# A change to a kernel

A Trainium2 kernel in Tile. Each change is traced through the code before it is run; then its result is given, and at the end why.

## The inputs

From the reference program:

~~~python
D_MODEL = 1024
BATCH = 1
SEQ = 1024
DEPTH = 1
DA_HEADS = 4
DA_QK_DIM = 64
DA_V_DIM = 2 * DA_QK_DIM
DA_QK_WIDTH = DA_HEADS * 2 * DA_QK_DIM
DA_WIDTH = DA_HEADS * DA_V_DIM
DN_HEADS = 4
DN_K_DIM = 128
DN_V_DIM = 128
DN_WIDTH = DN_HEADS * DN_V_DIM
DN_QKV_WIDTH = DN_HEADS * (2 * DN_K_DIM + DN_V_DIM)
CONV_WIDTH = 4
CHUNK = 64
MIX_WIDTH = DA_WIDTH + DN_WIDTH
D_FF = 4 * D_MODEL
Q_BLOCK = 128
EPS = 1e-6
IN_WIDTH = 2 * DA_QK_WIDTH + DA_WIDTH + DN_QKV_WIDTH + DN_WIDTH + 2 * DN_HEADS
SPLIT_1 = DA_QK_WIDTH
SPLIT_2 = SPLIT_1 + DA_QK_WIDTH
SPLIT_3 = SPLIT_2 + DA_WIDTH
SPLIT_4 = SPLIT_3 + DN_QKV_WIDTH
SPLIT_5 = SPLIT_4 + DN_WIDTH
SPLIT_6 = SPLIT_5 + DN_HEADS
kernel_name = "hymba_diffattn_gdn_sqrelu"
_drawn_inputs = setup_inputs
def setup_inputs(seed: int = 0) -> dict:
    key = jax.random.key(seed)
    ks = jax.random.split(key, 20)
    f32 = jnp.float32
    nrm = lambda k, shape, s: jax.random.normal(k, shape, f32) * s
    dt = jnp.exp(jax.random.uniform(ks[12], (DEPTH, DN_HEADS), f32, math.log(1e-3), math.log(1e-1)))
    return {
        "x": jax.random.normal(ks[0], (BATCH, SEQ, D_MODEL), f32),
        "norm1_w": 1.0 + nrm(ks[1], (DEPTH, D_MODEL), 0.02),
        "w_in": nrm(ks[2], (DEPTH, D_MODEL, IN_WIDTH), D_MODEL ** -0.5),
        "lambda_q1": nrm(ks[3], (DEPTH, DA_QK_DIM), 0.1),
        "lambda_k1": nrm(ks[4], (DEPTH, DA_QK_DIM), 0.1),
        "lambda_q2": nrm(ks[5], (DEPTH, DA_QK_DIM), 0.1),
        "lambda_k2": nrm(ks[6], (DEPTH, DA_QK_DIM), 0.1),
        "q_norm_w": 1.0 + nrm(ks[7], (DEPTH, DA_QK_DIM), 0.02),
        "k_norm_w": 1.0 + nrm(ks[8], (DEPTH, DA_QK_DIM), 0.02),
        "da_out_norm_w": 1.0 + nrm(ks[9], (DEPTH, DA_V_DIM), 0.02),
        "conv_w": nrm(ks[10], (DEPTH, CONV_WIDTH, DN_QKV_WIDTH), CONV_WIDTH ** -0.5),
        "A_log": jnp.log(jax.random.uniform(ks[11], (DEPTH, DN_HEADS), f32, 1.0, 16.0)),
        "dt_bias": dt + jnp.log(-jnp.expm1(-dt)),
        "dn_out_norm_w": 1.0 + nrm(ks[13], (DEPTH, DN_V_DIM), 0.02),
        "w_out": nrm(ks[14], (DEPTH, MIX_WIDTH, D_MODEL), MIX_WIDTH ** -0.5),
        "norm2_w": 1.0 + nrm(ks[15], (DEPTH, D_MODEL), 0.02),
        "w_up": nrm(ks[16], (DEPTH, D_MODEL, D_FF), D_MODEL ** -0.5),
        "w_down": nrm(ks[17], (DEPTH, D_FF, D_MODEL), D_FF ** -0.5),
    }
def setup_inputs(seed=0):
    import zlib
    import numpy as np
    out = dict(_drawn_inputs(seed))
    spreads = {}
    factors = {'lambda_q1': 4.156,
     'lambda_k1': 3.019,
     'lambda_q2': 8.0,
     'q_norm_w': 5.334,
     'k_norm_w': 5.876,
     'da_out_norm_w': 5.063,
     'dn_out_norm_w': 7.342,
     'norm2_w': 3.504}
    for name, (base, spread) in spreads.items():
        noise = np.random.default_rng([zlib.crc32(name.encode()), seed]).standard_normal(out[name].shape)
        drawn = base * np.exp(spread * noise) if base else spread * noise
        out[name] = __import__('jax').numpy.asarray(drawn.astype(out[name].dtype))
    for name, factor in factors.items():
        out[name] = (out[name] * factor).astype(out[name].dtype)
    return out
~~~

## The kernel

This version passes the check below. Parts that the changes do not touch are left out, as marked.

~~~python
import math
from contextlib import ExitStack
import concourse.bass as bass
import concourse.tile as tile
from concourse import mybir
from concourse.masks import make_identity
from concourse._compat import with_exitstack
F32 = mybir.dt.float32
F32R = mybir.dt.float32r
BF16 = mybir.dt.bfloat16
AF = mybir.ActivationFunctionType
ALU = mybir.AluOpType
AX = mybir.AxisListType
PSUM = bass.MemoryType.PSUM
DRAM = bass.MemoryType.DRAM
P = 128
SEQ = 1024
DM = 1024
KB = DM // P
NT = SEQ // P
HEADS = 4
DQK = 64
FF = 4096
EPS = 1e-6
LAM_INIT = 0.8 - 0.6 * math.exp(0.0)
# ... lines 26 to 31 stand in the diff
LOADS = 400.0
STORES = 1200.0
MODES = 400.0
# ... lines 35 to 37 left out
class Task:
    def __init__(self, prio, gen, group):
        self.prio, self.gen, self.group = prio, gen, group
        self.done, self.ready, self.want, self.issued = None, 0.0, None, None
class Interleave:
    HOP = 180.0
    def __init__(self, now):
        self.now = self.t = self.clock = now
        self.free = dict.fromkeys("SVGP", now)
        self.held, self.streams, self.tasks, self.count, self.open = {}, [], [], 0, {}
        self.queues = dict(P=now, G=now)
    def add(self, prio, gen, delay=0.0, res=None):
        self.streams.append([prio, self.count, gen, self.now + delay, res])
        self.count += 1
        self.streams.sort(key=lambda x: x[:2])
    def pe(self, ns):
        self.now += ns
        self.t = self.now
    def task(self, prio, gen, group=None):
        self.count += 1
        x = Task((prio, self.count), gen, group)
        x.ready = self.t + self.HOP
        self.open[group] = self.open.get(group, 0) + 1
        self.tasks.append(x)
        self.go_on(x)
        return x
    def go_on(self, x):
        try:
            x.want = next(x.gen)
        except StopIteration:
            x.done = x.ready
            self.open[x.group] -= 1
            self.tasks.remove(x)
    def at(self, want):
        if want is None:
# ... lines 73 to 126 left out
    def hold(self, res, until=1e12):
        self.held[res] = until
    def leave(self, res):
        self.held[res] = self.t + self.HOP
    def first(self, name):
        both = ("qsc", "rsc") if name == "sc" else [(name, i) for i in range(2)]
        return min(both, key=lambda x: self.held.get(x, 0.0))
    def bank(self, name, at=0.0):
        yield at, [name]
        res = self.first(name)
        self.held[res] = 1e12
# ... lines 138 to 161 left out
def vec(n, extra=0.0):
    return "V", 68.0 + 1.045 * n + extra
# ... lines 164 to 169 left out
def when(f):
    return lambda: -1e12 if f() else None
# ... lines 172 to 178 left out
):
    nc = tc.nc
    V, S, G, T = nc.vector, nc.scalar, nc.gpsimd, nc.tensor
# ... lines 182 to 185 left out
    const = ctx.enter_context(tc.tile_pool(name="const", bufs=1))
# ... lines 187 to 190 left out
    wpool = wctx.enter_context(tc.tile_pool(name="wpool", bufs=1, side="right"))
    whpool = wctx.enter_context(tc.tile_pool(name="whpool", bufs=1, side="right"))
# ... lines 193 to 200 left out
        pool, shape, dt, bufs = FORMS[tag]
# ... lines 202 to 206 left out
    for tag in ("wraw", "wL0", 0, 1, 2, "wL1", "padL", "wH0", "nss", "nr", "nrt", 3, "wH1", "padH"):
        if tag in FORMS:
            ahead[tag] = laid(tag)
        elif tag in range(4):
            smalls.append((wpool, whpool)[tag // 3].tile([P, 32], F32, name=f"small{tag}"))
# ... lines 212 to 247 left out
    def nat(ps, tb, w, c0, c1, k0=0, nk=KB):
# ... lines 249 to 257 left out
    ident = const.tile([P, P], F32, name="ident")
# ... lines 259 to 281 left out
    pj = pctx.enter_context(tc.tile_pool(name="pj", bufs=2, space=PSUM))
    hctx = ctx.enter_context(ExitStack())
    p1ctx = ctx.enter_context(ExitStack())
    ph = hctx.enter_context(tc.tile_pool(name="ph", bufs=2, space=PSUM, side="right"))
# ... lines 286 to 288 left out
    sp = spctx.enter_context(tc.tile_pool(name="sp", bufs=1, reuse_waits="tile"))
    gpctx = ExitStack()
    gp = gpctx.enter_context(tc.tile_pool(name="gp", bufs=1))
# ... lines 292 to 305 left out
    def load_xT(tb, parts=1):
# ... lines 307 to 336 left out
        ps = pool.tile([P, 512], F32, tag=tag, name="ps_z")
# ... lines 338 to 347 left out
        ps = pool.tile([P, 512], F32, tag=tag, name="ps_z")
# ... lines 349 to 359 left out
        ps = pool.tile([P, 512], F32, tag=tag, name="ps_z")
# ... lines 361 to 365 left out
    def z_gate(tb, u, ps, raw=False):
# ... lines 367 to 405 left out
        ps = pm.tile([P, 512], F32, tag="pm", name="ps_r")
# ... lines 407 to 426 left out
    tri = sp.tile([P, P], F32, name="tri")
# ... lines 428 to 430 left out
    G.affine_select(caus_f, caus_f, pattern=[[-1, P]], compare_op=ALU.is_ge, fill=-1.0e30,
                    base=0, channel_multiplier=1)
    G.affine_select(tri, ones, pattern=[[1, P]], compare_op=ALU.is_ge, fill=0.0,
                    base=0, channel_multiplier=-1)
# ... lines 435 to 438 left out
    with tc.manual_schedule(engines={T.engine, V.engine, S.engine, G.engine}):
# ... lines 440 to 483 left out
        parts = z_scale_parts(3)
# ... lines 485 to 502 left out
        for tb in range(3, NT):
            for u in range(2):
                nxt, at = spread_at.get((tb, u), (None, 0))
                z[tb, u] = z_mm(tb, u, *pools[tb], nxt, at)
                if nxt is not None:
                    parts = z_scale_parts(nxt)
                    next(parts)
# ... lines 510 to 512 left out
                    next(parts)
                    if nxt == 5:
                        z_square(7)
                    last = next(parts)
# ... lines 517 to 534 left out
    V.tensor_copy(identb, ident)
    caus = const.tile([P, P], BF16, name="caus")
    V.tensor_copy(caus, caus_f)
    rows = gp.tile([50, P], F32, name="rows")
    nc.sync.dma_start(rows[0:48, :], conv_w[0].rearrange("w (u p) -> (w u) p", p=P))
    for i, wv in ((48, q_norm_w), (49, k_norm_w)):
# ... lines 541 to 551 stand in the diff
        nc.sync.dma_start(lamt[:, i, :], lv.partition_broadcast(P))
    lamp = gp.tile([P, 2, DQK], F32, name="lamp")
    lamv = lamt.rearrange("p (a b) d -> p a b d", b=2)
    V.tensor_tensor(lamp, lamv[:, :, 0, :], lamv[:, :, 1, :], ALU.mult)
    lams = gp.tile([P, 2], F32, name="lams")
    V.tensor_reduce(lams, lamp, axis=AX.X, op=ALU.add)
# ... lines 558 to 566 left out
    v4 = lambda t: t.rearrange("p (c d) -> p c d", d=P)
# ... lines 568 to 599 left out
    ps = ph.tile([P, 512], F32, tag="ph", name="ps_g")
# ... lines 601 to 615 left out
    ND = 6
# ... lines 617 to 619 left out
    right = dict(reuse_waits="tile", side="right")
    left = dict(reuse_waits="tile")
# ... lines 622 to 625 left out
    ae = actx.enter_context(tc.tile_pool(name="ae", bufs=4, **right))
# ... lines 627 to 644 left out
    ssq, rvs, rq = smalls[:3]
# ... lines 646 to 656 left out
    def bc_mask(t):
        return t.unsqueeze(1).broadcast_to([P, 4, P])
    flow = Interleave(BEGIN)
    flow.free.update(BEFORE)
    MK = 512 + P
    used, users = {}, {}
    def take(tag, n):
        yield when(lambda: used.get(tag, 0) < n)
        used[tag] = used.get(tag, 0) + 1
    def drop(tag):
        used[tag] -= 1
    def released(n):
        users[n] -= 1
        if users[n] == 0:
            drop("k2")
    def put(run, n):
        return "P", 480.0, run, n, True, True
    def park_of(h, hf, slot):
        return park_d[h, 4 * hf:4 * hf + 4, :, slot, :]
    tapped, copied, turned_in, dts, dts_at, masked_at, lt, lt_at, W = set(), set(), {}, {}, {}, {}, {}, {}, {}
    grams_in = []
    def convolved(n, r, ps):
        kind, pr = DN_UNITS[n // 4]
        hf = n % 2
# ... lines 681 to 683 left out
        yield when(lambda: hf == 0 and (n < 8 or n - 8 in tapped and n - 7 in tapped) or hf == 1 and n - 1 in copied)
        yield act(512, False, 20.0)
# ... lines 686 to 691 stand in the diff
        S.activation(y, cp[:, 3 + b:3 + b + 512], AF.Copy, scale=pv[:, 36 + u:37 + u])
        for wi in (2, 1, 0):
            yield vec(512, 60)
            V.scalar_tensor_tensor(y, cp[:, wi + b:wi + b + 512], pv[:, 12 * wi + u:12 * wi + u + 1],
                                   y, ALU.mult, ALU.add)
        tapped.add(n)
        if kind == 1:
            yield from take("cth", 2)
# ... lines 700 to 702 left out
            yield from take("k2", 3)
# ... lines 704 to 707 left out
            drop("cth")
        else:
            yield when(lambda: len(dts_at) == 8)
            yield from take("k2", 3)
# ... lines 712 to 715 left out
        drop("cy")
        users[n] = (3, 3, 1)[(1, 0, 2).index(kind)]
        if kind < 2:
            flow.task(2, parked(n, h, hf, 3 * (1 - kind), o), "dn")
            grams_in.append((n, h, hf, o, flow.t))
        if kind == 0:
            flow.task(2, squared(n, h, hf, o), "dn")
        else:
            flow.task(2, token_major(n, h, hf, kind, o), "dn")
    def parked(n, h, hf, slot, o):
        yield put(512, 512)
# ... lines 727 to 732 stand in the diff
        t = ta("kt", 2)
        V.transpose(t, o)
        yield None
        released(n)
        dst = park_of(h, hf, slot).rearrange("c p d -> (c p) d")
        for a in range(4):
            s = slice(32 * a, 32 * a + 32)
            yield put(128, 512)
            nc.sync.dma_start(dst[:, s].rearrange("(b s) r -> s b r", s=32),
                              t[s].rearrange("s (b r) -> s b r", r=32))
        yield None
        drop("kt")
    def squared(n, h, hf, o):
        yield from take("sq", 1)
        yield act(512, False, 20.0)
        sq = ta("sq", 1)
        S.activation(sq, o, AF.Square)
        yield from take("kt", 2)
# ... lines 751 to 754 left out
        drop("sq")
        released(n)
        yield vec(512)
        m = 16 * (2 * h + hf)
        V.tensor_reduce(part[:, m:m + 16], t.rearrange("p (b i) -> p b i", i=32), axis=AX.X, op=ALU.add)
# ... lines 760 to 770 stand in the diff
            nc.sync.dma_start(v4(k2), park_of(h, hf, 0).rearrange("c p d -> p c d"))
            yield None
            krs[h, hf] = k2
    def grams():
        for m in range(16):
            def at():
# ... lines 777 to 783 stand in the diff
            flow.hold(r)
            l = o if n < 8 else krs[h, hf]
# ... lines 786 to 791 left out
            flow.task(1, (lower if n < 8 else crossed)(n, h, hf, r, ps), "dn")
            state["grams"] = m + 1
    def lower(n, h, hf, r, ps):
# ... lines 795 to 797 left out
        V.tensor_tensor(L, ps, dts[h, hf], ALU.mult)
        used["lw"] = used.get("lw", 0) + 1
        flow.leave(r)
        lt[h, hf] = L
        released(n)
        flow.task(3, masked(h, hf), "dn")
        for b in range(4):
            bs = slice(32 * b, 32 * b + 32)
            p0 = 32 * b + 8 * h + 4 * hf
            yield put(128, 128)
            nc.sync.dma_start(fsx_d[p0:p0 + 4, :].rearrange("c (j i) -> j c i", i=32), v4(L[bs, :])[:, :, bs])
# ... lines 809 to 817 stand in the diff
        yield from take("qk", 2)
        yield vec(512)
        qk = ta("qk", 2)
        V.tensor_tensor(qk, ps, dts[h, hf], ALU.mult)
        flow.leave(r)
        released(n)
        drop("kr")
        yield put(512, 512)
# ... lines 826 to 835 stand in the diff
        for h in range(HEADS):
            for hf in range(2):
                yield from take("row", 2)
                i = cidx(h, 4 * hf)
                yield "G", 590.0, 2048, P, False, True
                row = ta("row", 2)
                nc.gpsimd.dma_start(row, cg_d[i:i + 4, :].rearrange("i t -> (i t)").partition_broadcast(P))
                flow.task(1, decayed(h, hf, row, flow.landed + flow.HOP), "dn")
    def decayed(h, hf, row, at):
        yield at
        i = cidx(h, 4 * hf)
        dt = dts[h, hf] = dtms[h][:, 512 * hf:512 * hf + 512]
# ... lines 848 to 853 left out
        drop("row")
        dts_at[h, hf] = flow.t + flow.HOP
    def inverted():
        yield when(lambda: state["fsx"] == 8)
        yield load(4096)
        nc.sync.dma_start(fx, fsx_d)
        yield vec(32)
        V.tensor_scalar(skx, fx[:, ::33], 4.0 * EPS, None, ALU.add)
        yield vec(32, 200)
        V.reciprocal(rx, skx)
        yield vec(32)
        V.tensor_tensor(bpx, rx, betax, ALU.mult)
        flow.task(2, columns(), "dn")
        fxv = fx.rearrange("p (j i) -> p j i", i=32)
        fgv = fg.rearrange("p (r c) -> p r c", c=32)
        yield vec(1024)
        V.tensor_tensor(fxv, fxv, bpx.unsqueeze(2).broadcast_to([P, 32, 32]), ALU.mult)
        for j in range(31):
            m = 31 - j
            yield "V", 2 * vec(m * (j + 1))[1]
            tv = ft[:, :m * (j + 1)].rearrange("p (m c) -> p m c", m=m)
            V.tensor_tensor(tv, fxv[:, j, j + 1:32].unsqueeze(2).broadcast_to([P, m, j + 1]),
                            fgv[:, j, 0:j + 1].unsqueeze(1).broadcast_to([P, m, j + 1]), ALU.mult)
            V.tensor_tensor(fgv[:, j + 1:32, 0:j + 1], fgv[:, j + 1:32, 0:j + 1], tv, ALU.subtract)
        yield put(4096, P)
        nc.sync.dma_start(fsg_d, fg)
        yield None
        state["inv"] = True
    def columns():
# ... lines 883 to 887 left out
        G.tensor_tensor(vsc, sk, poshalf, ALU.pow)
# ... lines 889 to 894 left out
        for hf in range(2):
# ... lines 896 to 902 left out
    def summed_queries(r, ps):
        yield vec(P)
        V.tensor_copy(qs.rearrange("t (b x) -> t x b", b=4), ps[0:32, 0:P].rearrange("t (x b) -> t x b", b=4))
        flow.leave(r)
# ... lines 907 to 915 left out
        G.tensor_tensor(rq, t, neghalf, ALU.pow)
        state["rq"] = True
    def filled(h, hf, z):
        yield when(lambda: state["inv"])
        yield from take(f"gb{h}", 1)
        for b in range(4):
# ... lines 922 to 924 left out
            nc.sync.dma_start(v4(gbs[h][bs, :])[:, :, bs], fsg_d[p0:p0 + 4, :].rearrange("c (r k) -> r c k", k=32))
        yield from take("lw", 10)
        yield vec(512, 25)
        z[h] = sp.tile([P, 512], F32, tag="lw", name="W", bufs=10)
        V.transpose(z[h], gbs[h])
    def lower_part(h, r, ps, pb):
        yield from take("pb", 2)
        yield vec(384)
        pb[h] = pbs[h % 2]
        V.tensor_tensor(v4(pb[h])[:, :, 0:96], v4(ps)[:, :, 0:96], bc_mask(blk)[:, :, 0:96], ALU.mult)
        flow.leave(r)
    def horner_step(h, r, ps, z, m):
        zv, pv4 = v4(z[h])[0:m, :, P - m:P], v4(ps)[0:m, :, 0:m]
# ... lines 938 to 943 left out
        flow.leave(r)
    def weighted_inverse(h, hf, z):
        yield vec(512)
        V.tensor_tensor(v4(z[h]), v4(z[h]), bc_col(cols4(vsc, h, hf)), ALU.mult)
        yield None
        W[h, hf] = z[h]
        state["W"] += 1
    both_pb = ah.tile([P, 1024], F32, tag="vt", name="pb")
    pbs = [both_pb[:, 512 * i:512 * i + 512] for i in range(2)]
    def side_work():
        turn = [0]
        def ph_bank():
            turn[0] += 1
            return "ph", turn[0] % 2
# ... lines 958 to 971 stand in the diff
        T.matmul(ps[0:32, 0:P], sel, part, start=True, stop=True)
        flow.hold(r)
        flow.pe(fp32(P))
        flow.task(1, summed_queries(r, ps), "dn")
        for hs, hf in (((0, 1), 0), ((2, 3), 0), ((0, 1), 1), ((2, 3), 1)):
# ... lines 977 to 979 left out
            for h in hs:
                r = ph_bank()
                yield lambda: known(t[h], lambda: lt_at.get((h, hf))), r
                ps = ph.tile([P, 512], F32, tag="ph", name="ps_p")
# ... lines 984 to 986 left out
                flow.hold(r)
                flow.pe(4 * fp32(96))
                drop(f"gb{h}")
                drop("lw")
                t[h] = flow.task(1, lower_part(h, r, ps, pb))
            for m in (96, 64, 32):
                for h in hs:
                    r = ph_bank()
                    yield t[h], r
                    ps = ph.tile([P, 512], F32, tag="ph", name="ps_h")
# ... lines 997 to 999 left out
                    flow.hold(r)
                    flow.pe(4 * fp32(m))
                    if m == 32:
                        drop("pb")
# ... lines 1004 to 1007 left out
        yield when(lambda: state["W"] == 8), None
        state["horner"] = True
    def dn_units():
        for i in range(ND):
            state["begun"] = i
            job = jobs[i]
            for x in range(4):
# ... lines 1015 to 1018 left out
                yield piece_ready(job, 0), r
                flow.hold(r)
                wh, wl = job["w"]
                ps = pj.tile([P, 512], F32, tag="pj", name="ps_dn")
                for k in range(KB):
# ... lines 1024 to 1027 left out
                    if k < KB - 1:
                        yield piece_ready(job, (k + 1) // 2), None
                flow.task(2, convolved(4 * i + x, r, ps), "dn")
        state["dn"] = True
    def proj_units():
        yield from dn_units()
        yield from da_units()
    def held_until(key, gen):
        yield when(lambda: state[key]), None
        yield from gen()
    def opened():
        nonlocal pA, pB, sb, ap, sr, sd, px, qsc, mk
        yield when(lambda: state["dn"] and state["grams"] == 16 and state["rq"] and not flow.open["dn"])
# ... lines 1041 to 1044 left out
        pB = s2ctx.enter_context(tc.tile_pool(name="pB", bufs=1, space=PSUM, **left))
# ... lines 1046 to 1048 left out
        sd = sdctx.enter_context(tc.tile_pool(name="sd", bufs=1, **right))
        mk = ap.tile([P, MK], BF16, name="mk")
        pools["ap"], pools["ah"] = ap, ah
        state["open"] = True
# ... lines 1053 to 1055 left out
        yield when(lambda: state["horner"])
        hctx.close()
        px = qctx.enter_context(tc.tile_pool(name="px", bufs=1, space=PSUM, **right))
        qsc = scctx.enter_context(tc.tile_pool(name="qsc", bufs=1, space=PSUM, **right))
# ... lines 1060 to 1073 stand in the diff
        yield vec(n)
        t = pool.tile([P, n], F32, tag=tag, name=tag, bufs=bufs) if pool else laid(tag)
        V.tensor_scalar(t, ss, scale, EPS, ALU.mult, ALU.add)
        yield powr(n)
        G.tensor_tensor(o, t, neghalf[:, :n], ALU.pow)
    pieces, jobs, landings, rounds, runs = [], [dict(make=None, n=4, ready=[0.0] * 4, w=first_unit)], [], [0], []
    def plan(gate, srcs, make, first=False):
        job = dict(gate=gate, make=make, n=len(srcs), ready=[])
        jobs.append(job)
        pieces.extend(srcs)
        runs.extend([(512, 512) if first else (2048, P)] * len(srcs))
        return job
    def plan_unit(gate, src, k0=0, nk=KB):
        width = src.shape[-1]
        st = nk // 4
        def make(job):
            job["w"] = [staged(t)[:, :nk * width].rearrange("p (k c) -> p k c", k=nk) for t in ("wH", "wL")]
            return [[w[:, k:k + st, :] for w in job["w"]] for k in range(0, nk, st)]
        return plan(gate, [src[:, k0 + k:k0 + k + st, :] for k in range(0, nk, st)], make)
    def piece_ready(job, q):
        return lambda: job["ready"][q] if len(job["ready"]) > q else None
    def weight_loads():
        yield BEGIN + 9000.0
        for i, src in enumerate(pieces):
            yield when(lambda i=i: rounds[0] > i - 2)
            t = laid("wraw")[:, :512].rearrange("p (k c) -> p k c", k=src.shape[1])
# ... lines 1100 to 1109 stand in the diff
                yield act(512, )
                S.copy(hi, raw)
                yield vec(512)
                V.tensor_tensor(lo, raw, hi.bitcast(F32), ALU.subtract)
                job["ready"].append(flow.t + flow.HOP)
                i += 1
                rounds[0] = i
    def scan():
        St, pks = {}, {}
        yield when(lambda: state["open"] and state["W"] >= 4), None
# ... lines 1120 to 1133 left out
        def solved(c, y4, taken):
            yield act(512)
            S.copy(y4, psA)
            if c < NT - 1:
# ... lines 1138 to 1143 left out
        def weighted(c, w4):
            yield vec(512)
            V.tensor_tensor(v4(w4), v4(psA), bc_col(kds[:, c::8]), ALU.mult)
        def updated(c):
            yield when(lambda: state["o1"] >= c)
# ... lines 1149 to 1158 left out
        for c in range(NT):
# ... lines 1160 to 1169 left out
            if c > 1:
                yield when(lambda: state["o2"] >= c - 1), None
            if c == 4:
                yield when(lambda: state["W"] == 8), None
            for h in range(HEADS):
                T.matmul(PA[h], W[h, c // 4][:, (c % 4) * P:(c % 4 + 1) * P], rr[h], start=True, stop=True)
# ... lines 1176 to 1178 left out
            if c < NT - 1:
# ... lines 1180 to 1182 left out
            if c + 1 < NT:
                loads = flow.task(2, chunk_loads(c + 1))
            yield t if c < NT - 1 else y_at, None
            Sold = dict(St)
            for h in range(HEADS):
                yy[h] = y4[:, h * P:(h + 1) * P]
                if c < NT - 1:
                    T.matmul(PA[h], pk[:, h, 1, :], w4[:, h * P:(h + 1) * P], start=True, stop=True)
            if c < NT - 1:
                flow.pe(4 * fp32(P))
                t = flow.task(0, updated(c))
# ... lines 1194 to 1200 stand in the diff
            yield when(lambda: state["o2"] >= c)
            for h in range(HEADS):
# ... lines 1203 to 1205 left out
        def gate_load():
            yield when(lambda: state["gates"] >= c)
            zg[0] = sb.tile([P, 512], F32, tag="zgt", name="zgt", bufs=1)
# ... lines 1209 to 1214 stand in the diff
            o1 = pB.tile([P, 512], F32, tag="pB", name="ps_o1")
            for h in range(HEADS):
                T.matmul(o1[:, h * P:(h + 1) * P], pkb[h][:, 0, :], Sold[h], start=True, stop=True)
            flow.hold("pB")
            flow.pe(4 * fp32(P))
            def decayed():
                yield vec(512)
                V.tensor_tensor(v4(oc), v4(o1), bc_col(eg[:, c::8]), ALU.mult)
                flow.leave("pB")
            t = flow.task(1, decayed())
            state["o1"] += 1
            yield t, "pB"
        else:
            state["o1"] += 1
        yield y_at, "pB"
        o2 = pB.tile([P, 512], F32, tag="pB", name="ps_o2")
        for h in range(HEADS):
            T.matmul(o2[:, h * P:(h + 1) * P], pkb[h][:, 1, :], yy[h], start=True, stop=True)
        flow.hold("pB")
        flow.pe(4 * fp32(P))
        state["o2"] += 1
        def finished():
            if c > 0:
                yield vec(512)
                V.tensor_tensor(oc, oc, o2, ALU.add)
            else:
                yield act(512)
                S.copy(oc, o2)
            flow.leave("pB")
            if c > 0:
                yield ends[c - 1]
            so = sb.tile([P, 4], F32, tag="so", name="so", bufs=2)
            osq = sb.tile([P, P], F32, tag="osq", name="osq", bufs=1)
            for h in range(HEADS):
                i = cidx(h, c)
                yield act(P, True)
                S.activation(osq, oc[:, h * P:(h + 1) * P], AF.Square, scale=rq[:, i:i + 1], accum_out=so[:, h:h + 1])
            f = sb.tile([P, 4], F32, tag="of", name="of", bufs=2)
            yield from root(f, so, 1.0 / P, sb, "oft", 4)
            yield vec(4)
            V.tensor_tensor(f, f, rq[:, c::8], ALU.mult)
            yield gates
# ... lines 1257 to 1261 left out
            yield vec(512, 25)
            V.transpose(oc, zgt)
# ... lines 1264 to 1269 stand in the diff
                mp = ctx.enter_context(tc.tile_pool(name="mp", bufs=1, **left))
                pools["mp"] = mp
                for tb in tiles:
                    accs[tb] = row_tile("acc")
                pools["a2"] = bctx.enter_context(tc.tile_pool(name="a2", bufs=1, **left))
                pools["be"] = bctx.enter_context(tc.tile_pool(name="be", bufs=2, **left))
                pools["rsc"] = scctx.enter_context(tc.tile_pool(name="rsc", bufs=1, space=PSUM, **right))
                state["scan"] = True
        ends[c] = flow.task(3, finished())
# ... lines 1279 to 1281 left out
    def x_loads():
        yield when(lambda: state["scan"])
# ... lines 1284 to 1288 left out
    accs, over = {}, set()
# ... lines 1290 to 1292 left out
    state.update(bank=1)
    def exp_first():
        yield when(lambda: state["open"])
# ... lines 1296 to 1299 left out
    parts, roots_at, kept_at = {}, {}, {}
# ... lines 1301 to 1303 left out
    def chain(kind, h):
# ... lines 1305 to 1309 left out
        V.transpose(pT, parts.pop((kind, h))[0])
# ... lines 1311 to 1331 left out
        yield from root(rr, rs, 1.0 / DQK, sr, "rt", 16, 2)
# ... lines 1333 to 1342 left out
    def stored_half(kind, h, hf, a):
        yield store(2048)
        nc.gpsimd.dma_start(qk_d[4 * kind + h][:, 512 * hf:512 * hf + 512], a)
        yield None
# ... lines 1347 to 1354 stand in the diff
        a = sd.tile([P, 512], F32, tag="a", name="qk", bufs=3)
        S.activation(a, ps, AF.Copy, scale=qw if kind == 0 else kw)
        flow.task(1, stored_half(kind, h, hf, a), "sd")
        yield act(512)
        S.activation(ps, ps, AF.Square)
        yield vec(512, 25)
        tq = sd.tile([P, 512], F32, tag="tq", name="tq", bufs=1)
        V.transpose(tq, ps)
        flow.leave(r)
        yield vec(512)
        part = parts.setdefault((kind, h), [None, 0])
        if part[0] is None:
            part[0] = small("part")
        V.tensor_reduce(part[0][:, 16 * hf:16 * hf + 16], tq.rearrange("p (b i) -> p b i", i=32), axis=AX.X, op=ALU.add)
        part[1] += 1
        if part[1] == 2:
            flow.task(1, chain(kind, h), "att")
    def v_row(tb, r, ps):
        yield when(lambda: state["rows"] < 3)
        state["rows"] += 1
# ... lines 1375 to 1377 left out
        flow.leave(r)
# ... lines 1379 to 1381 left out
        state["rows"] -= 1
        v_kept.add(tb)
    v_kept = set()
    state.update(chains=0)
    def da_units():
        i = ND
        def taken():
            state["units"] += 2
        def spent(n):
            flow.pe(3 * n * fp32r(512))
        for kind, g in STEPS:
            state["begun"] = i
            if kind == 2:
                ja, jb = jobs[i], jobs[i + 1]
                for j in range(0, NT, 2):
                    rs = [turn_bank() for _ in range(2)]
                    ps = []
                    for half in range(2):
                        job = (ja, jb)[half]
                        wh, wl = job["w"] if job["ready"] else (None, None)
                        for x in range(2):
                            tb = j + x
                            sl = slice(tb * P, (tb + 1) * P)
                            yield piece_ready(job, 0), rs[x] if half == 0 else None
                            if half == 0:
                                flow.hold(rs[x])
                                ps.append(pj.tile([P, 512], F32, tag="pj", name="ps_v"))
                            wh, wl = job["w"]
# ... lines 1410 to 1424 left out
            job = jobs[i]
# ... lines 1426 to 1449 left out
        aw = dctx.enter_context(tc.tile_pool(name="aw", bufs=1, **right))
        w2b0.append(aw.tile([P, DM], F32, name="w2b0"))
        pools["ax"] = dctx.enter_context(tc.tile_pool(name="ax", bufs=1, **right))
# ... lines 1453 to 1459 left out
    state.update(w2b0=False)
# ... lines 1461 to 1519 left out
    def scores():
        asked, group, holders, joins = [0], [], ([], []), set()
        def open_unit(u):
# ... lines 1523 to 1533 left out
            for m in range(2):
                asked[0] += 1
                later = state["scan"] and asked[0] % 3 == 0
                pe.append((pools["be"] if later else ae).tile([P, SEQ], F32, tag="pexp", name="pexp"))
# ... lines 1538 to 1602 left out
        def fits(u, at, second=False):
# ... lines 1604 to 1617 left out
        def free(*names):
# ... lines 1619 to 1695 left out
                at = ap.tile([P, 512], F32, tag="at", name="at", bufs=2)
# ... lines 1697 to 1749 left out
    tiles = list(reversed(range(NT)))
    landed, hns, rows_of, rows_got, loads = {}, {}, {}, {}, []
    stored = {}
    state.update(rows_due=0)
# ... lines 1754 to 1782 left out
    def turn_last():
# ... lines 1784 to 1806 left out
        pools["tp"] = tp = tpctx.enter_context(tc.tile_pool(name="tp", bufs=1, **left))
        for i in range(3):
            T_ops.append([tp.tile([P, 4, 512], F32R, tag=f"T{i}{x}", name=f"T{i}{x}") for x in "hl"])
        pools["uz"] = tpctx.enter_context(tc.tile_pool(name="uz", bufs=1, **left))
        pools["te"] = te = tctx.enter_context(tc.tile_pool(name="te", bufs=1, **left))
# ... lines 1812 to 1822 left out
    state.update(closing=False, w2b=False)
    def outproj():
# ... lines 1825 to 1847 left out
        def norm2(tb, pos, after):
# ... lines 1849 to 1866 left out
            yield from root(r, ss[:, 0:1], 1.0 / DM, None, "nrt", 1)
# ... lines 1868 to 1871 left out
            if early:
                flow.open["w2b0"] -= 1
# ... lines 1874 to 1876 left out
        for n in range(2):
            state["begun"] = NJ + n
            for tb in tiles:
                yield lambda: landed.get((tb, 4)), None
                yield from half(jobs[NJ + n], 1, n, tb)
        state["begun"] = NJ + 2
        todo = [(n, i) for n in range(2) for i in range(NT)]
        left0, last = NT, 0
        flow.add(6, up_first())
        flow.add(4.5, backs())
        def fits(n, i):
            t = landed.get((tiles[i], 0))
            return t is not None and t <= flow.now and len(jobs[NJ + 2 + n]["ready"]) == 4 and jobs[NJ + 2 + n]["ready"][3] <= flow.now + 2000 and (n == 0 or (0, i) not in todo) and (
                n == 0 or i < 4 or state["free"])
        while todo:
            todo.sort(key=lambda x: (x[0] == last, x))
            j = next((j for j, (n, i) in enumerate(todo) if fits(n, i)), None)
            if j is None:
                yield flow.now + 50, None
                continue
# ... lines 1897 to 1902 stand in the diff
                    state["first"] = True
            else:
                flow.task(2, norm2(tiles[i], i, t), "n2")
        yield when(lambda: len(normed2) == NT and not flow.open["n2"] and not flow.open["pf"]), None
# ... lines 1907 to 1912 left out
    normed_at, held_back, banks, normed2, raws, kept, u, ups = {}, [], {}, set(), [], {}, {}, {}
    raws_at = []
    k1, k2, tok1, tok2 = slice(0, 4), slice(4, 8), slice(512, 1024), slice(0, 512)
    state.update(back=0)
# ... lines 1917 to 1919 left out
    def turn_a(hn, d):
# ... lines 1921 to 1924 left out
        for i in range(2):
            r = yield from flow.bank("px")
            ps = bank_tile(px, r, "ps_tr")
            for j in range(4):
                T.transpose(ps[:, j * P:(j + 1) * P], hn[i][:, j * P:(j + 1) * P], ident)
            flow.pe(4 * TR)
            def taken(i=i, r=r, ps=ps):
# ... lines 1932 to 1939 left out
                flow.leave(r)
                if i == 1:
                    normed_at[d] = flow.t + flow.HOP
            ts.append(flow.task(1, taken()))
# ... lines 1944 to 2007 left out
    def plan_first(gate, g):
        srcs = [w_up_v[:, ks, 512 * g + p * P:512 * g + p * P + P] for ks in (k1, k2) for p in range(2)]
        def make(job):
            ops = []
            for tag in ("wH", ("wL", "wH")[g]):
                o = staged(tag)[:, :2048].rearrange("p (a k c) -> p a k c", a=2, k=4)
                ops.append((o[:, 0], o[:, 1]))
            job["w"] = ops
            return [[x[:, :, p * P:p * P + P] for x in o] for o in ops for p in range(2)]
        return plan(gate, srcs, make, True)
# ... lines 2018 to 2026 left out
    def up_first():
        yield when(lambda: state["free"] and len([d for d in normed_at if d < 4]) == 4), None
        yield max(normed_at[d] for d in range(4)), None
        for g in range(2):
            job = jobs[NJ + 4 + g]
            for i in range(2):
# ... lines 2033 to 2038 left out
                else:
                    yield when(lambda: len(normed_at) == NT), None
                    bank = banks["Z"] = [bank_tile(px, ("px", p), f"Z{p}") for p in range(2)]
                for p in range(2):
                    yield piece_ready(job, 2 * i + p), None
                    for k in prod_up(bank[p], job["w"][i], p, H_OPS[i + 1], True, i == 1):
# ... lines 2045 to 2047 left out
                    if (g, i, p) == (0, 1, 0):
                        state["second"] = True
                    elif (g, i, p) == (0, 1, 1):
                        flow.task(3, read_first())
    state.update(second=False)
# ... lines 2053 to 2065 left out
    def act2(t, src=None):
        S.activation(t, t if src is None else src, AF.Relu)
        S.activation(t, t, AF.Square)
    for i, (kind, pr) in enumerate(DN_UNITS[1:]):
        plan_unit(lambda i=i: state["begun"] >= i, w_units[4 + 2 * kind + pr])
    NJ = ND
    for kind, g in STEPS:
        for k0 in (0, 4) if kind == 2 else (0,):
            gate = lambda i=NJ: state["begun"] >= i - 1
# ... lines 2075 to 2077 left out
                plan_unit(gate, w_units[2 * kind + g])
            NJ += 1
# ... lines 2080 to 2086 stand in the diff
    flow.add(3.5, held_until("px", values))
# ... lines 2088 to 2100 stand in the diff
    flow.task(1, query_loads(), "att")
    flow.task(2, head_loads(0, "ap", lambda: 4 in roots_at, lambda: True), "att")
    flow.task(3, head_loads(1, "ah", lambda: 5 in roots_at, lambda: True), "att")
    flow.task(2, head_loads(2, "ap", lambda: 6 in roots_at and state["started"] >= NT, lambda: state["valued"] >= NT),
              "att")
    flow.task(2, head_loads(3, "ah", lambda: 7 in roots_at and state["started"] >= 2 * NT,
                            lambda: state["valued"] >= 2 * NT), "att")
    with tc.manual_schedule(engines={T.engine, V.engine, S.engine, G.engine, nc.sync.engine}):
# ... lines 2109 to 2115 left out
    octx.enter_context(tc.tile_pool(name="pad", bufs=1, **right)).tile([P, 40], F32, name="pad")
# ... lines 2117 to 2131 left out
    w = {0: dict(zip("abcd", raws))}
# ... lines 2133 to 2166 left out
    def held(stage, tbs=range(4)):
# ... lines 2168 to 2231 left out
    todo = [(0, 7), (1, 5), (0, 4)]
# ... lines 2233 to 2295 left out
    def down(kg, wd, i, flip, n, out, start, stop):
# ... lines 2297 to 2299 left out
        def leave(t):
            tb = t + (4 if half == 0 else 0)
            o = accs[tb][:, ns]
            V.tensor_tensor(o, o, bank[t], ALU.add)
            if kg == NK - 1 and i in (2, 3, 7, 4):
                nc.sync.dma_start(out2[tb * P:(tb + 1) * P, ns], o)
# ... lines 2306 to 2337 left out
    pools["uc"] = tpctx.enter_context(tc.tile_pool(name="uc", bufs=1, **left))
    urs.append(pools["uc"].tile([P, 4, 512], F32, name="ur3"))
# ... lines 2340 to 2373 left out
def _laid_out(_np, inputs):
# ... lines 2375 to 2378 left out
    units = w_in[:, :, :3072].reshape(P, KB, 12, 256).transpose(2, 0, 1, 3)
    units = _np.concatenate([units[:4], units[6:]])
# ... lines 2381 to 2384 left out
    return dict(inputs, x_cols=x_cols, w1_cols=w1_cols, w_z=w_z, w_units=units, w_v=w_v, w_halves=halves)
def kernel(**inputs):
# ... lines 2387 to 2394 left out
    for name in _INS:
        a = _np.ascontiguousarray(inputs[name])
        arrays[f"in_{name}_dram"] = a
        args.append(nc.dram_tensor(f"in_{name}_dram", a.shape, _mybir.dt.from_np(a.dtype), kind="ExternalInput").ap())
    for i, (shape, dtype) in enumerate(_OUTS):
        dt = _mybir.dt.from_np(_np.dtype(dtype))
        args.append(nc.dram_tensor(f"out_{i}_dram", shape, dt, kind="ExternalOutput").ap())
# ... lines 2402 to 2406 left out
~~~

## The check

Each version is built for the chip and then run in the instruction-level simulator with its race detector on. The run must end, and the outputs must be finite and agree with the reference within bounds. A version can fail by a data race, a semaphore race, a deadlock, NaN or inf, wrong values, a read of memory that it has not written, or a refusal by the build. The simulator fills memory that was never written with NaN and refuses most reads of bytes that still belong to an earlier tile. Tile gives a tile its slot at its first write; tiles of one tag take their slots in the order in which the code first writes them, while other ready work may be reordered; a deadlock over slots is found when the kernel is built.

## Change 1, to the kernel above

~~~diff
--- before.py
+++ after.py
@@ -26,6 +26,7 @@
 UC = 260
 BEGIN = 57100.0
 BEFORE = dict(S=BEGIN + 6500.0, V=BEGIN + 6500.0, P=BEGIN + 4000.0, G=BEGIN + 7000.0)
+VECTORS_AT = BEGIN + 4200.0
 SUMS_AT = BEGIN + 14000.0
 AHEAD = 3
 RINGS = 1.3
@@ -541,11 +542,7 @@
         for j in range(2):
             nc.sync.dma_start(rows[i:i + 1, j * DQK:(j + 1) * DQK], wv)
     pv = const.tile([P, 50], F32, name="pv")
-    ps = ph.tile([P, 512], F32, tag="ph", name="ps_pv")
-    T.transpose(ps[:, :50], rows, ident[:50, :50])
-    V.tensor_copy(pv, ps[:, :50])
     qw = const.tile([P, 1], F32, name="qw")
-    V.tensor_scalar(qw, pv[:, 48:49], DQK ** -0.5, None, ALU.mult)
     kw = pv[:, 49:50]
     lamt = gp.tile([P, 4, DQK], F32, name="lamt")
     for i, lv in enumerate((lambda_q1, lambda_k1, lambda_q2, lambda_k2)):
@@ -686,6 +683,7 @@
         S.copy(cp[:, 3 + b:3 + b + 512], ps)
         flow.leave(r)
         copied.add(n)
+        yield when(lambda: state["pv"])
         yield from take("cy", 2)
         yield act(512, False, 140.0)
         y = ta("cy", 2)
@@ -727,6 +725,8 @@
         nc.sync.dma_start(park_of(h, hf, slot).rearrange("c p d -> p c d"), v4(o))
         yield None
         released(n)
+        if slot == 0:
+            kept_keys.add((h, hf))
     def token_major(n, h, hf, slot, o):
         yield from take("kt", 2)
         yield vec(512, 25)
@@ -760,11 +760,11 @@
         yield None
         drop("kt")
         state["parts"] += 1
-    krs = {}
+    krs, kept_keys = {}, set()
     def key_loads():
         for m in range(8):
             h, hf = m // 2, m % 2
-            yield when(lambda: state["fsx"] >= 8 - (m == 0))
+            yield when(lambda: state["begun"] >= 1 and (h, hf) in kept_keys)
             yield from take("kr", 2)
             yield ("P", 480.0, 512, 512, False, True)
             k2 = ta("kr", 2)
@@ -777,7 +777,7 @@
                 if len(grams_in) <= m:
                     return None
                 n, h, hf, o, t = grams_in[m]
-                return t if n < 8 or (h, hf) in krs else None
+                return t + 300.0 if n < 8 or (h, hf) in krs else None
             r = "g", m % 4
             yield at, r
             n, h, hf, o, t = grams_in[m]
@@ -809,9 +809,9 @@
         yield None
         state["fsx"] += 1
     def masked(h, hf):
-        yield "G", 1290.0
-        V_ = v4(dts[h, hf])
-        G.tensor_tensor(V_, V_, bc_mask(tri), ALU.mult)
+        yield vec(512)
+        d4 = v4(dts[h, hf])
+        V.tensor_tensor(d4, d4, bc_mask(tri), ALU.mult)
         masked_at[h, hf] = flow.t + flow.HOP
     def crossed(n, h, hf, r, ps):
         yield lambda: masked_at.get((h, hf))
@@ -826,10 +826,17 @@
         nc.sync.dma_start(park_of(h, hf, 4).rearrange("c p d -> p c d"), v4(qk))
         yield None
         drop("qk")
-    def decay_rows(ps):
+    def vectors(r, ps):
+        yield vec(50)
+        V.tensor_copy(pv, ps[:, :50])
+        flow.leave(r)
+        state["pv"] = True
+        yield vec(1)
+        V.tensor_scalar(qw, pv[:, 48:49], DQK ** -0.5, None, ALU.mult)
+    def decay_rows(r, ps):
         yield vec(P)
         V.tensor_copy(cgr, ps[0:32, 0:P])
-        flow.leave(("ph", 0))
+        flow.leave(r)
         yield put(512, 32)
         nc.sync.dma_start(cg_d, cgr)
         yield None
@@ -958,14 +965,20 @@
         def known(*xs):
             ts = [flow.at(x) for x in xs]
             return None if None in ts else max(ts)
-        turn[0] = 1
-        yield SUMS_AT, None
         r = ph_bank()
+        yield VECTORS_AT, r
+        ps = ph.tile([P, 512], F32, tag="ph", name="ps_pv")
+        T.transpose(ps[:, :50], rows, ident[:50, :50])
+        flow.hold(r)
+        flow.pe(TR)
+        flow.task(0, vectors(r, ps), "dn")
+        r = ph_bank()
+        yield SUMS_AT, r
         ps = ph.tile([P, 512], F32, tag="ph", name="ps_r")
         T.transpose(ps[0:32, 0:P], cg[:, 0:32], ident)
         flow.hold(r)
         flow.pe(TR)
-        flow.task(0, decay_rows(ps), "dn")
+        flow.task(0, decay_rows(r, ps), "dn")
         r = ph_bank()
         yield when(lambda: state["parts"] == 8), r
         ps = ph.tile([P, 512], F32, tag="ph", name="ps_s")
@@ -1060,14 +1073,14 @@
         state["px"] = True
     def bank_tile(pool, res, name):
         return pool.tile([P, 512], F32, tag=f"{res[0]}{res[1]}", name=name)
-    state = dict(dn=False, inv=False, horner=False, rq=False, W=0, parts=0, fsx=0, grams=0, open=False, px=False, scan=False, proj=False, attn=False, free=False, out=False, o1=0, o2=0, gates=0, begun=0, units=0,
+    state = dict(done=False, pv=False, dn=False, inv=False, horner=False, rq=False, W=0, parts=0, fsx=0, grams=0, open=False, px=False, scan=False, proj=False, attn=False, free=False, out=False, o1=0, o2=0, gates=0, begun=0, units=0,
                  rows=0, started=0, popped=0, valued=0, first=False, op=0)
     pools, T_ops = {}, []
     tctx, tpctx = ExitStack(), ExitStack()
     HF = (slice(0, 64), slice(64, 128))
     TR = 110.0
     def fp32(n):
-        return max(2.0 * n / 2.4, 106.7) * 2.0 + 5.0
+        return max(2.0 * n / 2.4, 53.3) * 2.0 + 5.0
     def fp32r(n):
         return max(n / 2.4 + 13.3, 112.0)
     def root(o, ss, scale, pool, tag, n, bufs=1):
@@ -1100,10 +1113,13 @@
             yield load(*runs[i], False)
             nc.sync.dma_start(t, src)
             landings.append((t, flow.landed + 500.0))
+    rounding = []
     def weight_rounds():
         i = 0
         for job in jobs[1:]:
             yield when(job["gate"])
+            if job is jobs[-1]:
+                rounding[0].prio = (1, 0)
             for hi, lo in job["make"](job):
                 yield lambda i=i: landings[i][1] if len(landings) > i else None
                 raw = landings[i][0]
@@ -1194,7 +1210,7 @@
             flow.add(1, scan_out(c, Sold, yy, y_at))
             if c < NT - 1:
                 yield t, None
-    ends = {}
+    ends, mixed = {}, set()
     def scan_out(c, Sold, yy, y_at):
         pkb, zg = {}, {}
         def chunk_loads():
@@ -1209,6 +1225,7 @@
             yield load(2048)
             nc.sync.dma_start(zg[0], zg_d[c])
         loads, gates = flow.task(2, chunk_loads()), flow.task(3, gate_load())
+        yield when(lambda: c < 2 or c - 2 in mixed), None
         yield loads, "pB"
         oc = sb.tile([P, 512], F32, tag="oc", name="oc", bufs=2)
         if c > 0:
@@ -1264,6 +1281,9 @@
             state["gates"] += 1
             yield store(2048)
             nc.gpsimd.dma_start(mixn_d[c], oc)
+            if c < NT - 1:
+                yield None
+                mixed.add(c)
             if c == NT - 1:
                 s2ctx.close()
                 spctx.close()
@@ -1347,8 +1367,7 @@
         state["rows"] -= 1
         kept_at[kind, h, hf] = flow.t
     def squares(kind, h, hf, r, ps, first):
-        if first:
-            yield when(lambda: state["open"])
+        yield when(lambda: state["open"])
         yield when(lambda: state["rows"] < 3)
         state["rows"] += 1
         yield act(512)
@@ -1897,6 +1916,7 @@
             n, i = todo.pop(j)
             last = n
             t = yield from half(jobs[NJ + 2 + n], 0, n, tiles[i])
+            state["done"] = not todo
             if n == 0:
                 left0 -= 1
                 if left0 == 0:
@@ -2080,7 +2100,7 @@
     for i, (k0, n) in enumerate(((4, 0), (4, 1), (0, 0), (0, 1))):
         plan_unit(lambda i=i: state["begun"] >= NJ - 1 + i, w_halves[n], k0, 4)
     plan_first(lambda: state["first"], 0)
-    plan_first(lambda: state["second"] and state["out"], 1)
+    plan_first(lambda: state["second"] and state["done"], 1)
     flow.add(0.5, side_work())
     flow.add(1, grams())
     flow.add(0, scan())
@@ -2088,13 +2108,13 @@
     flow.add(3, held_until("px", scores))
     flow.add(4, proj_units())
     flow.task(2, key_loads(), "dn")
-    flow.task(2, inverted(), "dn")
+    flow.task(1, inverted(), "dn")
     flow.task(1, opened())
     flow.add(1.5, turn_last())
     flow.add(5, outproj())
     flow.task(1, exp_first())
     flow.task(4, weight_loads())
-    flow.task(4, weight_rounds())
+    rounding.append(flow.task(4, weight_rounds()))
     flow.task(5, x_loads())
     flow.task(3, mix_loads())
     flow.task(3, feed())
~~~

### Trace

1. Hunks in order.
- `VECTORS_AT = BEGIN + 4200.0`: a model time.
- The `ps_pv` transpose, the `pv` copy and the `qw` scale leave the prologue; tiles `pv`, `qw` stay.
- `convolved`: new gate on `state["pv"]`.
- `parked`: `kept_keys.add((h, hf))` for slot 0 of `park_d`.
- `key_loads`: gate moves from `state["fsx"]` to `begun >= 1` and `kept_keys`; tag `kr`.
- `grams`: ready time plus 300.
- `masked`: the multiply on `dts` with `tri` moves from GpSimd to VectorE.
- New `vectors(r, ps)` writes `pv`, `qw`; `decay_rows` takes `r`.
- `side_work`: a new `ph` tile `ps_pv`; `turn[0] = 1` removed.
- `state` gains `done`, `pv`; `fp32` floor halves.
- `weight_rounds`: priority raised for the last job.
- `scan_out`: gate on `mixed` before tag `oc` (2 slots).
- `squares`: always gated on `state["open"]`.
- `outproj` sets `state["done"]`; the second `plan_first` gate uses it.
- Priorities of `inverted`; `rounding.append`.

2. Is `pv` written before its first read? `vectors` emits `V.tensor_copy(pv, ps[:, :50])` and only then sets `state["pv"] = True`. In `convolved` the gate stands after `copied.add(n)` and before `scale=pv[:, 36 + u:37 + u]` and `pv[:, 12 * wi + u:...]`. For u up to 11 the columns are at most 47, inside the 50 written. The transpose writes `ps[:50 columns]` on all 128 partitions from `rows` [50, 128], fp32, a legal TensorE output; VectorE reads PSUM legally. `rows[0:48]` and rows 48, 49 (two halves of 64) are all loaded in the prologue. The read is traced after the write, so Tile draws the RAW edge.

3. `qw` and `kw`. `state["pv"]` is set one step before `qw` is written. The printed reader is `scale=qw if kind == 0 else kw` in `squares`, now behind `state["open"]`. `opened` waits for `not flow.open["dn"]`, and `vectors` is in group "dn", so it has ended. `state["dn"]` and 16 grams are also required, which need `convolved` past the `pv` gate, so `vectors` was created by then. Closed by the gate in `opened`. Lines 558 to 615 are left out; whether they read `pv` is not printed.

4. Lifetime of `rows`. It lives in `gp`, whose `gpctx` is not entered in `ctx` and is closed by hand. The transpose now reads it at model time 61300, inside the scheduled region. `gpctx.close()` is not among the printed lines; lines 1041 to 1044 in `opened` and lines 617 to 644 are left out. Pools opened at 626 to 644 use `right`, while `gp` is a left pool above `sp`. The deciding line is not printed, so this stays an open risk and not a finding.

5. `ph` slots, `bufs=2`. Before: `ps_pv`, `ps_g` in the prologue, then `ps_r` with `turn` 1→2, r = ("ph", 0). After: `ps_g` first, then `ps_pv` turn 1, r = ("ph", 1); `ps_r` turn 2, r = ("ph", 0); `ps_s` turn 3, r = ("ph", 1). The order of first writes alternates as the model banks do, and the count of tiles is unchanged. `ps_pv` is the second tile if the omitted lines allocate no earlier `ph` tile, and then it needs no release. `ps_r` needs `ps_g` freed, whose readers are traced in the prologue. `ps_s` yields on ("ph", 1), which `vectors` leaves just after emitting its copy, so the freeing read is traced before the next write. No cycle arises. The two live tiles sit in different banks.

6. Does the `pv` gate stall the model? `convolved(0)` copies out of its `pj` bank and leaves r before the gate. `side_work` waits only on time 61300 and a free bank; `vectors` waits only on VectorE. Nothing there depends on `convolved`.

7. `key_loads` against `park_d` slot 0. In `convolved`, slot = `3 * (1 - kind)`: kind 1 gives 0, kind 0 gives 3. `parked` emits the store to `park_of(h, hf, 0)`, yields, then adds (h, hf). The load is traced after that store. Is it ordered? The Trainium skill, DMA: Bandwidth & Descriptors, states that two DMAs on the same queue are not ordered and that the reader must wait on the writer's completion semaphore. Both are traced inside the TileContext, which tracks RAW by access history and emits that wait. The store depends on `o` alone, so the wait on the sync queue cannot close a cycle. `token_major` writes slots 1 and 2 only.

8. Tag `kr`, 2 slots, now taken early. m = 0 → (0,0) and m = 1 → (0,1) are loaded; m = 2 waits in `take("kr", 2)` until `crossed` runs `drop("kr")`, after `V.tensor_tensor(qk, ps, ...)`, which is traced after the gram matmuls that read `krs`. No load is emitted into a held slot, so the sync queue is not blocked by a slot wait on later work. Query units arrive as n = 8, 9 with hf 0, 1; the order m = 0..7 is unchanged by the diff, and the last, m = 7 → (3,1), waits for the drop of m = 5. The `lower` tasks for n < 8 take no `kr`. The tag holds the same 2 slots, only longer; its pool is in omitted lines.

9. `masked` on VectorE. `lower` emits `V.tensor_tensor(L, ps, dts[h, hf], ...)` and then spawns `masked`, so the in-place write follows the unmasked read; `crossed` waits on `masked_at`. Both inputs are SBUF, 128 partitions, starting at partition 0, so the quadrant hang of the Trainium skill, VectorE: DVE Perf Modes, needs different start quadrants and does not apply. The form with a zero-step `bc_mask` gives [128, 4, 128] on both sides. The read-after-write from `decayed` gets Tile's semaphore.

10. Tag `oc`. c = 0, 1 pass the gate. c = 2 waits for 0 in `mixed`, added after the `mixn_d[0]` store that frees the slot. c = 7 needs 5, and 5 < NT − 1, so it is added. Can `finished(c-2)` depend on `scan_out(c)`? It waits on `ends[c-3]` and `gates`; `gate_load(c-2)` needs `state["gates"] >= c-2`, raised by `finished(c-3)`. All point backwards. `scan` waits on `o2 >= c - 1`, a longer delay only.

11. `state["done"]` and the last job. It turns true after the sixteenth `half` in `todo`, so the weights of jobs NJ+2 and NJ+3 have had all their reads traced. The gate also needs `second`, set at (g, i, p) = (0, 1, 0). The new `staged("wH")` tiles for g = 1 may now come earlier than under `out`, while job NJ+4 is read at (0, 1, 1). Slot counts are in the omitted `FORMS`. Those remaining matmuls wait on a piece already rounded, since `weight_rounds` runs jobs in sequence, so they do not wait on the new copy. `rounding[0]` is filled before the last job is reached, because `go_on` stops at the first gate. `(1, 0)` is a valid tuple priority.

12. Weighing. No printed line leads to a failure. The riskiest new access is the late `T.transpose(ps[:, :50], rows, ...)` and the read of `pv` that hangs on it, closed by `yield when(lambda: state["pv"])`; the early `park_d` load is closed by `kept_keys`. Remaining possibilities are a slot deadlock from the shifted timing and the unprinted lifetime of `gp`; neither is shown. The forecast is a pass.

Verdict before the run: it passes the check (chance of passing: 66 in 100).

### Result

The version deadlocked.

~~~text
DeadlockException: Deadlock detected!
Tile tq_2647 (needed by I-2648, InstStreamTranspose from kernel.py::1381) is waiting for a slot of tag 'tq' (without tag= or offset=, a tile's tag is its name) of pool 'sd' (bufs=1); all of that tag's slots are held by tq_2643.
If the tiles on a line above must be live at the same time, raise bufs= for their tag or give some of them another tag.
  line 2422, in kernel: with _tile.TileContext(nc, schedule_with_timeline_sim=True) as tc:
~~~

## Trying a fix

The message says that I-2648, a VectorE transpose, needs a slot for `tq_2647` while `tq_2643` holds the only slot of tag `tq` in pool `sd`. In `squares`, `V.transpose(tq, ps)` and the `V.tensor_reduce` that last reads `tq` stand in separate steps, with `yield vec(512)` between them. `state["rows"] < 3` lets several tasks in. Change 1 gates every `squares` on `state["open"]`, so halves in different banks likely resume together. One task's transpose can then be placed ahead of another's reduce. VectorE keeps that order: the transpose waits for a reduce queued behind it. A repair can admit one `tq` at a time, from before its transpose until its reduce is traced. `take` and `drop` do that and keep the new gate.

~~~diff
--- before.py
+++ after.py
@@ -1377,4 +1377,5 @@
         yield act(512)
         S.activation(ps, ps, AF.Square)
+        yield from take("tq", 1)
         yield vec(512, 25)
         tq = sd.tile([P, 512], F32, tag="tq", name="tq", bufs=1)
@@ -1386,4 +1387,5 @@
             part[0] = small("part")
         V.tensor_reduce(part[0][:, 16 * hf:16 * hf + 16], tq.rearrange("p (b i) -> p b i", i=32), axis=AX.X, op=ALU.add)
+        drop("tq")
         part[1] += 1
         if part[1] == 2:
~~~

With a count of one, the next transpose into `tq` is traced only after the previous reduce, so VectorE's order agrees with the slot order. The holder then waits only for VectorE in the model, so the counter closes no cycle there. No tile or space is added. A waiting task keeps its bank a little longer, which may shift later order. Another slot cycle, hidden behind this one in lines left out, is the main risk. Chance of passing: 77 in 100.

The patched version passed the check.

The pass confirms that serializing `tq` from transpose to reduce removes the deadlock; no chip ran the patched version. This cures the fault for the check and keeps every hunk of the change. It gives up placing another task's transpose between the two. That the halves resume together was a guess at left-out callers of `squares`, and no run tested the gate hunk alone. The pass also shows that the patched build meets no other slot cycle.

## Why change 1 failed

The deciding rule is that one engine's emitted order and the slot order have to agree: under `tc.manual_schedule`, a write that waits for a slot must not precede, on its own engine, the read that frees that slot. The code and the message give this. The Trainium skill, PSUM — Partial Sum Buffer, agrees that VectorE's queue is strict FIFO.

Before the change no printed line guarded the tag either, so likely only the modelled timing kept the tasks apart.

On a chip. The build stops while the instructions are being ordered, so no program exists and nothing reaches a chip.

The trace in hindsight. Step 1 listed "`squares`: always gated on `state["open"]`", but only step 3 returned to it, to show that `qw` is written in time. No step visited the tags inside `squares`, or asked whether the gate can release several waiting tasks together.

The printed body showed the exposure: `state["rows"] < 3` admits up to three tasks, `stored_half` lowers that count without regard to `tq`, and the tag has `bufs=1`. The tags `sq`, `kt`, `kr` and `qk` of the earlier tasks each have a `take`. Step 10 ran this test on `oc` but not on `tq`.

Step 12's "No printed line leads to a failure" is false, though it left a slot deadlock open. Step 5's "`ps_pv` is the second tile" rests on omitted lines and was unverified. The `gp` lifetime risk of step 4 was not the fault: the patched version keeps the late read of `rows` and passes.

To carry over. When a change moves a gate or the modelled timing of tasks emitted under `manual_schedule`, list every tag allocated in a task that can run in several instances, and compare `bufs` with the number of instances admitted. A yield between a tile's write and its last read on the same engine can close a slot deadlock where more instances than slots are admitted and no guard, such as `take`/`drop`, holds the next write back.
